# A change to a kernel

A Trainium2 kernel in raw Bass. Each change is traced through the code before it is run; then its result is given, and at the end why.

## The inputs

From the reference program:

~~~python
D_MODEL = 1024
BATCH = 1
SEQ = 256
DEPTH = 4
N_MIXERS = 3
N_A = (DEPTH + 2) // 3
N_B = (DEPTH + 1) // 3
N_C = DEPTH // 3
N_HEADS = 16
HEAD_DIM = D_MODEL // N_HEADS
D_FF = ((8 * D_MODEL // 3 + 127) // 128) * 128
ROPE_THETA = 500000.0
ROT_DIM = HEAD_DIM // 4
Q_BLOCK = 128
EPS = 1e-6
NEG = -1e30
MOBA_BLOCK = 256
MOBA_TOPK = 3
MOBA_Q_CHUNK = 32
MLA_Q_RANK = 384
MLA_KV_RANK = 256
MLA_NOPE = 64
MLA_ROPE = 32
MLA_V = 64
MLA_IN = MLA_Q_RANK + MLA_KV_RANK + MLA_ROPE
DEPTH_2 = 2
H_A = 4
DH_A = 64
W_A = H_A * 2 * DH_A
ROPE_THETA_2 = 10000.0
H_B = 8
N_B_2 = 64
W_B = H_B * N_B_2
R_W = 64
R_A = 64
R_G = 160
RWKV_LN_EPS = 64e-5
H_C = 4
DK_C = 128
DV_C = 128
W_C = H_C * DK_C
HGRN_CHUNK = 32
D_FF_2 = 2816
N_MOD = 9
P_A = 3 * W_A
P_B = 3 * W_B + R_W + R_A + R_G
P_C = 4 * W_C
P_G = 3 * D_MODEL
P_TOTAL = P_A + P_B + P_C + P_G
_drawn_inputs = setup_inputs
def setup_inputs(seed=0):
    out = dict(first_inputs(seed))
    for name, value in second_inputs(seed + 1).items():
        if name != "x":
            out[name + "_2"] = value
    return out
def setup_inputs(seed=0):
    import zlib
    import numpy as np
    out = dict(_drawn_inputs(seed))
    spreads = {}
    factors = {'norm_ffn1': 3.247,
     'norm_ffn2': 3.848,
     'mla_q_norm': 8.0,
     'mla_kv_norm': 8.0,
     'final_norm': 2.759,
     'norm_w_2': 6.021,
     'qk_norm_w_2': 22.105,
     'lambda_qk_2': 5.908,
     'subln_w_2': 200.0,
     'rwkv_w2_2': 4.087,
     'rwkv_a0_2': 8.0,
     'rwkv_k_k_2': 200.0,
     'rwkv_k_a_2': 4.399,
     'rwkv_ln_w_2': 200.0,
     'rwkv_ln_b_2': 200.0,
     'hgrn_lower_bounds_2': 8.0,
     'hgrn_norm_w_2': 37.126}
    for name, (base, spread) in spreads.items():
        noise = np.random.default_rng([zlib.crc32(name.encode()), seed]).standard_normal(out[name].shape)
        drawn = base * np.exp(spread * noise) if base else spread * noise
        out[name] = __import__('jax').numpy.asarray(drawn.astype(out[name].dtype))
    for name, factor in factors.items():
        out[name] = (out[name] * factor).astype(out[name].dtype)
    return out
~~~

## The kernel

This version passes the check below. Parts that the changes do not touch are left out, as marked.

~~~python
import math
from contextlib import ExitStack
import numpy as np
import concourse.bass as bass
from concourse import mybir
F32 = mybir.dt.float32
F32R = mybir.dt.float32r
I32 = mybir.dt.int32
ALU = mybir.AluOpType
ACT = mybir.ActivationFunctionType
AX = mybir.AxisListType
P = 128
D = 1024
KC = D // P
SEQ = 256
# ... lines 16 to 25 left out
N_PAIRS = N_HEADS // 2
# ... lines 27 to 46 left out
LEVELS = [1, 2, 4, 8, 16, 32, 64]
# ... lines 48 to 57 left out
MOD_ROWS = N_MOD * KC
VEC_ROWS = [VEC_1_ROWS, VEC_2_ROWS, VEC_2_ROWS, MOD_ROWS, MOD_ROWS]
DMA = 16
# ... lines 61 to 68 left out
    def half(self, per, add=0):
        fixed = per * (self.s // 2) + add
        return fixed if self.j is None else fixed + self.j * per
    def plus(self, k):
        return Step(self.s + k, self.j)
# ... lines 74 to 78 left out
        self.sem, self.first, self.order = sem, {}, []
# ... lines 80 to 83 left out
    def at(self, layer, name, k=0):
        return self.sem, layer * len(self.order) + self.first[name] + k
# ... lines 86 to 92 left out
        self.ffn = 0
        self.even = 0
        self.odd = 0
# ... lines 96 to 100 left out
        self.mod = 0
# ... lines 102 to 109 left out
        self.diff = 0
        self.scaled = 0
        self.landed = [0, 0]
        self.first = 0
        self.rows = 0
# ... lines 115 to 122 left out
def run_steps(engine, total, head, tail, step):
    for k in range(head):
        step(k, None)
    if total > head + tail:
        with engine.Fori(0, (total - head - tail) // 2) as j:
            for k in (head, head + 1):
                step(k, j)
    for k in range(total - tail, total):
        step(k, None)
def program(nc, A, out):
    ctx = ExitStack()
    with ctx:
        def sb(name, shape, dt=F32):
            return ctx.enter_context(nc.sbuf_tensor(name, shape, dt))
        def sem(name):
            return ctx.enter_context(nc.semaphore(name))
        bank = [ctx.enter_context(nc.psum_tensor(f"bank{i}", [P, 512], F32)) for i in range(8)]
        proj_ps = bank[0:2]
        turn_ps = bank[2]
        down_ps = bank[3:7]
        aux_ps = bank[7]
        whole = ExitStack()
        def sb_whole(name, shape):
            return whole.enter_context(nc.sbuf_tensor(name, shape, F32))
        wproj = [sb_whole(f"wproj{i}", [P, KC * 512]) for i in range(2)]
# ... lines 148 to 151 left out
        arena = sb_whole("arena", [P, ARENA])
        whole.close()
        hybrid_parts = ExitStack()
        def sb_hybrid(name, shape):
            return hybrid_parts.enter_context(nc.sbuf_tensor(name, shape, F32))
# ... lines 157 to 163 left out
        sb_hybrid("hybrid_under_gates", [P, GATES_AT - 2 * BC * SEQ - 2 * KC * 512])
# ... lines 165 to 170 stand in the diff
        wdown_lo = [sb(f"wdown_lo{i}", [P, 2, D]) for i in range(2)]
# ... lines 172 to 241 left out
        modcol = sb("modcol", [P, DEPTH_2, MOD_ROWS])
# ... lines 243 to 310 left out
        f_in = [[sem(f"ffn_in{odd}_{half}") for half in range(2)] for odd in range(2)]
# ... lines 312 to 335 left out
        ident_ready, rest_in = sem("ident_ready"), sem("rest_in")
# ... lines 337 to 342 stand in the diff
        head_ss, head_rs = sem("head_ss"), sem("head_rs")
# ... lines 344 to 347 left out
        rw_v = Events(sem("rwkv_vector"), ("kk_sq", 1), ("rk", 1), ("expo", 1), ("scaled", 1),
# ... lines 349 to 360 left out
        n_lv = len(LEVELS) + 1
        hg_abs, hg_ln = Events(sem("hgrn_abs"), ("abs", 1)), Events(sem("hgrn_ln"), ("ln", 1))
        hb_abs, hb_ln = Events(sem("hgrn_abs_lb"), ("abs", 1)), Events(sem("hgrn_ln_lb"), ("ln", 1))
        hg_ex = Events(sem("hgrn_exp"), ("ex", n_lv))
        hg_x = Events(sem("hgrn_x"), ("x", n_lv))
        hg_upd = Events(sem("hgrn_upd"), ("upd", n_lv))
        hg_acc = Events(sem("hgrn_acc"), ("acc", n_lv + 1))
        hg_s = Events(sem("hgrn_s"), ("s", n_lv + 1))
        hg_o = Events(sem("hgrn_o"), ("o", n_lv + 1))
# ... lines 370 to 372 left out
        hg_in = Events(sem("hgrn_in"), ("in", 1))
# ... lines 374 to 380 stand in the diff
            return x.rearrange("p c s -> p (c s)").rearrange("p (g h j) -> p g h j", h=2, j=m)
# ... lines 382 to 388 left out
        def _(pool):
# ... lines 390 to 532 left out
        def _(sp):
# ... lines 534 to 537 left out
            def ffn(gate, up, down, lead, after=None, small=None):
                def columns(f, w, d, gate=gate, up=up, dst=None, behind_ffn=True):
                    if dst is None:
                        if behind_ffn:
                            sp.wait_ge(rest_read, d.n(1, -1))
                        else:
                            room(w)
                        dst = wproj[w.odd][:, :]
                    dst = dst.rearrange("p (c n) -> p c n", c=KC)
                    for half in range(2):
                        rows = slice(half * BC, (half + 1) * BC)
                        for k, src in enumerate((gate, up)):
                            sp.dma_start(dst[:, rows, k * FFB:(k + 1) * FFB],
                                         src.rearrange("(c p) n -> p c n", p=P)[:, rows, bass.ds(f.n(FFB), FFB)]
                                         ).then_inc(f_in[d.odd][half], DMA)
                def rows(f, d):
                    if d.s >= 2:
                        sp.wait_ge(ff_down, d.n(1, -1))
                    sp.dma_start(wdown[d.odd][:], down.rearrange("(f c p) n -> f p c n", p=P, c=2)[
                        bass.ds(f.n(), 1)].rearrange("f p c n -> (f p) c n")).then_inc(d_in[d.odd], DMA)
                if lead:
                    columns(Step(0), Step(n.load), Step(n.ffn),
                            dst=early[1 - n.load % 2] if n.load else None, behind_ffn=False)
                def load(f, w, d):
                    columns(f.plus(1), w.plus(1), d.plus(1), behind_ffn=f.j is not None or f.s > 0 or not lead)
                    rows(f, d)
                    if small is not None and f.j is None and f.s == 0:
                        small()
                run_steps(sp, FF_STEPS - 1, 2, 0, lambda k, j:
                          load(Step(k, j), Step(n.load + k, j), Step(n.ffn + k, j)))
                if after is not None:
                    columns(Step(0), Step(n.load + FF_STEPS), Step(n.ffn + FF_STEPS), *after)
                rows(Step(FF_STEPS - 1), Step(n.ffn + FF_STEPS - 1))
                n.load += FF_STEPS
                n.ffn += FF_STEPS
# ... lines 573 to 581 left out
            def heads_mla(w_uq, w_ukv):
                def load(i, w):
                    room(w)
                    buf = wproj[w.odd]
                    sp.dma_start(buf[:, 0:576].rearrange("p (c n) -> p c n", c=3),
                                 w_uq.rearrange("(c p) n -> p c n", p=P)[:, :, bass.ds(i.n(192), 192)]
                                 ).then_inc(w_in[w.odd], DMA)
                    sp.dma_start(buf[:, 576:1088].rearrange("p (c n) -> p c n", c=2),
                                 w_ukv.rearrange("(c p) n -> p c n", p=P)[:, :, bass.ds(i.n(256), 256)]
                                 ).then_inc(w_in[w.odd], DMA)
                run_steps(sp, N_PAIRS, 0, 0, lambda k, j: load(Step(k, j), Step(n.load + k, j)))
                n.load += N_PAIRS
            def linear(w, blocks):
                kc = w.shape[0] // P
                for lo, width in blocks:
# ... lines 597 to 601 left out
                    for a, b in ((0, mid), (mid, kc)):
                        sp.dma_start(dst[:, a:b], src[:, a:b, lo:lo + width]).then_inc(w_in[st.odd], DMA)
                    n.load += 1
            def gate_block(l, b, w, lo):
# ... lines 606 to 619 stand in the diff
                return A[name][l, :, 0:D_FF], A[name][l, :, D_FF:]
            def gate_up_2(l, k):
                return A["ffn_w_gate_2"][l, k], A["ffn_w_up_2"][l, k]
            def small_loads():
                def row(i, at, vector):
                    rows = vector.shape[0] // P
                    sp.dma_start(vec_row[at:at + rows, i, :],
                                 vector.rearrange("(r f) -> r f", f=P)).then_inc(rest_in, DMA)
                sp.wait_ge(ident_ready, 1)
                for l in range(DEPTH_2):
                    whole = 14 * P
                    row(1 + l, VEC_2["mu"], A["rwkv_mu_2"][l, 0:whole])
                    sp.dma_start(vec_row[VEC_2["mu"] + 14:VEC_2["mu"] + 15, 1 + l, 0:P_B - whole],
                                  A["rwkv_mu_2"][l:l + 1, whole:P_B]).then_inc(rest_in, DMA)
# ... lines 634 to 642 left out
                with nc.allow_non_contiguous_dma("256 positions, once"):
                    sp.dma_start(pos_i[:, :], A["positions_2"].rearrange("b (t p) -> p (b t)", p=P)).then_inc(const_in, DMA)
                sp.dma_start(grow[:, :], A["final_norm"].rearrange("(a d) -> a d", a=1).broadcast_to([P, D])).then_inc(const_in, DMA)
# ... lines 646 to 680 left out
        def _(pe):
            n = Counts()
            def turn(kc):
                for g in range((kc + 1) // 2):
                    if g % 2 == 0:
                        ps, done, copied, k = turn_ps, tr_even, ev_even, n.even
                        n.even += 1
                    else:
                        ps, done, copied, k = aux_ps, tr_odd, ev_odd, n.odd
# ... lines 690 to 701 left out
            def turn_x(t, scaled):
                if scaled:
                    n.scaled += 1
                    pe.wait_ge(nm_scaled, n.scaled)
                elif n.hidden == 0:
                    pe.wait_ge(x_in, DMA)
                else:
                    pe.wait_ge(hid_ready, 2 * n.hidden - 1 + t)
                src = tok if scaled else hid
                for h in range(2):
                    for c in range(BC):
                        cols = slice((BC * h + c) * P, (BC * h + c + 1) * P)
                        last = nc.tensor.transpose(down_ps[2 * t + h][:, c * P:(c + 1) * P], src[:, t, cols],
                                                   ident[:, :])
                    last.then_inc(x_turned, 1)
# ... lines 717 to 729 left out
            def split_product(ps, lhsT, rhs, first, final):
                (a, a_lo), (b, b_lo) = lhsT, rhs
# ... lines 732 to 738 stand in the diff
                    lo, hi = (b[w.odd][:, :].rearrange("p (c n) -> p c n", c=KC) for b in (wproj_lo, wproj_hi))
# ... lines 740 to 818 left out
                n.hidden += 1
# ... lines 820 to 826 stand in the diff
                    then()
                down(last, False, True, (1,))
                if then is not None and scaled:
                    then()
# ... lines 831 to 841 left out
            def attend(kind, mid=None):
# ... lines 843 to 864 left out
                def turn_pair(i):
                    if kind == "sb":
                        pe.wait_ge(at_ev, i.n(2, 2))
                    else:
                        pe.wait_ge(at_prep, i.n(1, 1 - n.sb))
                    if i.s >= 1:
                        pe.wait_ge(at_turned, i.n())
                    if heads_cat:
                        for hd in range(2):
                            ps = (turn_ps, down_ps[2])[hd]
                            for s in range(2):
                                for t in range(NT):
                                    at = (s * NT + t) * P
                                    last = nc.tensor.transpose(ps[0:dk, at:at + P], cat[:, t, 2 * s + hd, :],
                                                               ident[:, :])
                    else:
                        for s in range(2):
                            for t in range(NT):
                                at = (s * NT + t) * P
                                last = nc.tensor.transpose(turn_ps[:, at:at + P],
                                                           pair_qkv(kind, i, n.pair)[:, t, s * P:(s + 1) * P],
                                                           ident[:, :])
                    last.then_inc(at_turn, 1)
                def scores(i, hd):
                    if hd == 0:
                        pe.wait_ge(at_turned, i.n(1, 1))
                    if i.s >= 1:
                        pe.wait_ge(at_l, i.n(2, -1 + hd))
                    if heads_cat:
                        m = qkT[0:dk, hd]
                    else:
                        m = qkT[DH * hd:DH * (hd + 1), 0]
                    for t in range(NT):
                        last = nc.tensor.matmul(down_ps[hd][:, t * SEQ:(t + 1) * SEQ], m[:, t * P:(t + 1) * P],
                                                m[:, SEQ:2 * SEQ], start=True, stop=True)
                    last.then_inc(at_s, 1)
# ... lines 901 to 924 left out
                def next_scores(i):
                    turn_pair(i)
                    scores(i, 0)
                    scores(i, 1)
# ... lines 929 to 941 left out
                def out_chunks(t, chunks):
                    w = Step(n.load + pairs)
                    if t == 0:
                        pe.wait_ge(w_in[w.odd], DMA * (n.landed[w.odd] + (2 if kind == "mla" else 3) * pairs // 2 + 2))
# ... lines 946 to 949 left out
                def hgrn_queries(half):
                    w = Step(n.load + pairs)
                    if half == 0:
                        pe.wait_ge(w_in[w.odd], DMA * (n.landed[w.odd] + 3 * pairs // 2 + 2))
                        pe.wait_ge(at_ev, Step(n.pair + pairs - 1).n(2, 2))
                    slot = wproj[w.odd][:, :].rearrange("p (c n) -> p c n", c=KC)
                    for q in range(2 * half, 2 * half + 2):
                        for c in range(KC):
                            last = nc.tensor.matmul(proj_ps[half][:, (q % 2) * SEQ:(q % 2 + 1) * SEQ],
# ... lines 959 to 964 stand in the diff
                        project_pair(i.plus(ahead), w.plus(ahead), 0)
                    if k and kind != "diff":
                        turn_outputs(i.plus(-1))
                    if k + ahead < pairs:
# ... lines 969 to 975 stand in the diff
                    elif more and kind == "diff":
                        turn_pair(i.plus(1))
                        if k == pairs - 2:
# ... lines 979 to 982 left out
                    elif more:
                        turn_probs(i, 0)
                        turn_probs(i, 1)
# ... lines 986 to 991 stand in the diff
# ... lines 992 to 999 left out
                pairs = 4 if kind == "diff" else N_PAIRS
# ... lines 1001 to 1009 left out
# ... lines 1010 to 1016 stand in the diff
                n.pair += pairs
                n.loaded(pairs, 2 if kind == "mla" else 3)
                if kind == "diff":
# ... lines 1020 to 1036 left out
            def mla():
# ... lines 1038 to 1041 left out
                pe.wait_ge(nm_scaled, n.scaled + 2)
# ... lines 1043 to 1046 left out
            def project_f(blocks, banks=proj_ps, free=False):
                for b, (lo, width) in enumerate(blocks):
                    w = Step(n.load)
                    slot = wproj[w.odd][:, 0:KC * width].rearrange("p (c n) -> p c n", c=KC)
                    for half in range(2):
# ... lines 1052 to 1062 left out
                                    slot[:, c, q * P:q * P + m], xT[:, c, :], start=(c == 0), stop=(c == KC - 1))
# ... lines 1064 to 1076 stand in the diff
                    pe.wait_ge(rows_taken, n.rows)
                for c in range(BC):
                    at = (3 * k + 2) * KC + BC * half + c
                    last = nc.tensor.matmul(aux_ps[:, c * P:(c + 1) * P], modcol[:, l, at:at + 1].broadcast_to([P, P]),
# ... lines 1081 to 1089 left out
            def rwkv(l):
# ... lines 1091 to 1196 left out
                for t in range(NT):
# ... lines 1198 to 1223 left out
                    if t == 0:
                        for c in range(BC):
# ... lines 1226 to 1228 left out
                            last = nc.tensor.matmul(down_ps[0][:, cols], kb_tok[:, 1, cols], u_neg[:, cols],
                                                    start=False, stop=True)
                        last.then_inc(*rw_pe.next("state"))
            def split_linear(l, b, x, w_x, kc, mid=None):
# ... lines 1233 to 1239 stand in the diff
                            half = c // (kc // 2)
                            if (of_x, of_w) == ("hi", "hi"):
                                pe.wait_ge(hy_hi, 2 * (HYB * l + b) + 1 + half)
                            elif of_w == "lo":
                                pe.wait_ge(hy_lo, 2 * (HYB * l + b) + 1 + half)
# ... lines 1245 to 1255 left out
                products(1, "hi", "lo", True, False).then_inc(hy_read, 1)
# ... lines 1257 to 1329 left out
            def turn_vectors():
                pe.wait_ge(masks_ready, 1)
                pe.wait_ge(rest_in, REST_DMAS * DMA)
# ... lines 1333 to 1337 left out
            pe.wait_ge(vec_in, VEC_DMAS * DMA)
            nc.tensor.transpose(turn_ps[:, 0:VEC_1_ROWS], vec_row[0:VEC_1_ROWS, 0, :],
# ... lines 1340 to 1352 stand in the diff
                n.small += SMALL_DMAS * DMA
                ffn(True, lambda: turn_x(0, True), {0: (l, 0, 0), 1: (l, 0, 1), 2: (l, 1, 0), 9: (l, 1, 1)})
                pe.wait_ge(rows_taken, n.rows)
# ... lines 1356 to 1358 left out
        def _(act):
            n = Counts()
            def square(t, final=False):
                if n.hidden == 0:
                    act.wait_ge(x_in, DMA)
# ... lines 1364 to 1399 left out
            def ffn(scaled, lead, ffn_next, final=False, besides={}):
                def step(k, st, w):
                    if k == FF_STEPS - 1:
                        round_rows(st)
                    for t in range(NT):
                        if k == 0:
                            round_columns(st.plus(1), w.plus(1), parts=[t])
                        act.wait_ge(proj_done, w.n(2, 1 + t))
                        if st.s >= 1:
                            act.wait_ge(ff_act, st.n(2, -1 + t))
                        if k == 0 and not scaled:
                            act.wait_ge(rstd_ready, n.rstd - 1 + t)
                        nc.scalar.activation(gate_sb[:, t, :], proj_ps[t][:, 0:FFB], ACT.Silu,
                                             scale=1.0 if scaled else rstd[:, t:t + 1]).then_inc(ff_silu, 1)
                    if k < FF_STEPS - 1:
                        round_rows(st)
                    act.wait_ge(ff_turn, st.n(1, 1))
                    if st.s >= 2:
                        act.wait_ge(ff_down, st.n(1, -1))
                    nc.scalar.copy(rounded(actT_hi[st.odd][:, :]), turn_ps[:, :]).then_inc(ff_copied, 1)
                    if k + 2 < FF_STEPS or k + 2 == FF_STEPS and ffn_next:
                        round_columns(st.plus(2), w.plus(2))
                    if k in besides:
                        besides[k]()
                if lead and n.ffn:
                    round_columns(Step(n.ffn), Step(n.load), early[1 - n.load % 2])
                for t in range(NT):
                    if scaled:
                        square(t)
                        if final:
                            square(t, True)
                        round_x(t)
                    else:
                        if t == 0 and n.ffn == 0:
                            round_columns(Step(n.ffn), Step(n.load), parts=[0])
                        round_x(t)
                        if t == 0 and n.ffn == 0:
                            round_columns(Step(n.ffn), Step(n.load), parts=[1])
                        square(t)
                n.rstd += 2
                if lead and n.ffn:
                    act.wait_ge(cols_lo, 2 * n.ffn + 2)
                run_steps(act, FF_STEPS, 3, 2, lambda k, j: step(k, Step(n.ffn + k, j), Step(n.load + k, j)))
                n.ffn += FF_STEPS
                n.load += FF_STEPS
# ... lines 1445 to 1576 left out
            def rwkv(l):
# ... lines 1578 to 1624 left out
                nc.scalar.copy(kb_tok[:, 1], down_ps[3][:, :]).then_inc(*rw_act.next("kb_c"))
# ... lines 1626 to 1630 left out
                for s in range(4 * LV):
                    if 3 <= s < 4 * (LV - 1) + 3:
                        act.wait_ge(*inv_turned.at(l, "turn", s - 3))
                        nc.scalar.copy(inv[(s - 3) % 4].rearrange("p q n -> p (q n)"),
                                       down_ps[2 + (s - 3) % 2][:, :]).then_inc(*inv_copied.next("copy"))
# ... lines 1636 to 1643 left out
            def round_block(l, b, halves=range(2)):
                st = Step(n.load + b)
                kc = BC if b % 2 and b < 12 else KC
# ... lines 1647 to 1655 stand in the diff
                flat = "p c s -> p (c s)"
# ... lines 1657 to 1668 left out
                for i, m in enumerate(LEVELS + [P]):
# ... lines 1670 to 1679 left out
                    if i == 1:
                        for half in range(2):
                            chunks = slice(half * BC, (half + 1) * BC)
# ... lines 1683 to 1694 left out
            def hybrid(l):
# ... lines 1696 to 1718 left out
                for g in range(4):
                    ps, done, seen = ((turn_ps, tr_even, n.even), (aux_ps, tr_odd, n.odd))[g % 2]
# ... lines 1721 to 1791 left out
        def _(v):
# ... lines 1793 to 1849 left out
            def copy_even(kc, gain=None, bias=None, dst=xT):
                for g in range(0, (kc + 1) // 2, 2):
                    v.wait_ge(tr_even, n.even + 1)
                    for c in range(2 * g, min(2 * g + 2, kc)):
# ... lines 1854 to 1856 left out
                        elif bias is None:
                            last = V.tensor_scalar(dst[:, c, :], src, gain(c), None, ALU.mult)
                        else:
                            last = V.tensor_scalar(dst[:, c, :], src, gain(c), bias(c), ALU.mult, ALU.add)
# ... lines 1861 to 1867 stand in the diff
                        v.wait_ge(ff_silu, st.n(2, 1 + t))
# ... lines 1869 to 1886 left out
                    if k in rows:
                        take_row(*rows[k])
                    if k == FF_STEPS - 1 and layer is not None:
                        layer_scalars(layer)
# ... lines 1891 to 1898 stand in the diff
                            last = mod_columns(l)
# ... lines 1900 to 1933 left out
            def attend(kind, layer=None):
# ... lines 1935 to 2046 left out
                pairs = 4 if kind == "diff" else N_PAIRS
                ahead = 2 if kind == "diff" else 1
                for k in range(ahead):
# ... lines 2050 to 2055 stand in the diff
                    n.sb += pairs
            def add_linear(blocks, then, gated=False):
# ... lines 2058 to 2082 left out
            def mla(then):
# ... lines 2084 to 2101 left out
                out_proj(KC, then)
            def final_norm(t):
                n.rstd += 1
# ... lines 2105 to 2116 stand in the diff
                cols = modcol[:, l].rearrange("p (a b) -> p a b", a=3)
# ... lines 2118 to 2121 left out
            def take_row(k, half):
                n.rows += 1
                v.wait_ge(rows_made, n.rows)
                V.tensor_copy(modrow[:, k, half * 512:(half + 1) * 512], aux_ps[:, :]).then_inc(rows_taken, 1)
# ... lines 2126 to 2226 left out
                v.sem_inc(*rw_v.next("scaled"))
# ... lines 2228 to 2287 left out
                v.drain()
# ... lines 2289 to 2295 stand in the diff
                    V.tensor_tensor(rounded(rest[:, chunks, :]), raw[:, chunks, :], block_hi(b)[:, chunks, :],
                                    ALU.subtract).then_inc(hy_lo, 1)
            def hgrn(l):
# ... lines 2299 to 2309 left out
                def take(i):
# ... lines 2311 to 2314 left out
                    else:
                        m = ident[:, :] if i == 0 else lvl[:, i - 1, :]
                        if i >= 2:
                            v.wait_ge(*hg_o.at(l, "o", i - 2))
# ... lines 2319 to 2341 left out
                for half in range(2):
                    chunks = slice(half * BC, (half + 1) * BC)
# ... lines 2344 to 2375 left out
            def hybrid(l, then):
# ... lines 2377 to 2380 left out
                for i in range(3):
                    for h, (lo, width) in enumerate(WO_BLOCKS):
                        b = 4 * i + 2 * h
# ... lines 2384 to 2393 stand in the diff
                            sum_at = tok[:, t, lo:lo + width]
                            if i == 0:
                                V.tensor_tensor(sum_at, proj_ps[t][:, :], gate[:, t, :], ALU.mult).then_inc(ln_ev, 1)
                            else:
# ... lines 2398 to 2410 stand in the diff
                    V.tensor_tensor(rounded(x_lo[:, 2 * g:2 * g + 2, :]), ps[:, :].rearrange("p (c s) -> p c s", c=2),
# ... lines 2412 to 2421 left out
            def take_vectors():
# ... lines 2423 to 2456 left out
            def terms():
# ... lines 2458 to 2462 left out
            def term_sums():
# ... lines 2464 to 2490 left out
            enter_ffn(0, gained(0), False, True)
# ... lines 2492 to 2498 stand in the diff
                    v.wait_ge(trig_ready, 1)
# ... lines 2500 to 2508 left out
                if l < DEPTH - 1:
                    ffn(True, lambda: enter_ffn(0, gained(3 * l + 3), False),
                        behind={0: positions, 1: turns, 2: remainders, 9: angles, 10: bounds} if l == 0 else {})
# ... lines 2512 to 2527 left out
ARENA = 20224
# ... lines 2529 to 2531 left out
# ... lines 2532 to 2537 stand in the diff
REST_DMAS = DEPTH_2 * 15
# ... lines 2539 to 2544 stand in the diff
def _two_pi_parts():
    parts, rest = [], 2 * math.pi
# ... lines 2547 to 2580 left out
~~~

## The check

Each version is built for the chip and then run in the instruction-level simulator with its race detector on. The run must end, and the outputs must be finite and agree with the reference within bounds. A version can fail by a data race, a semaphore race, a deadlock, NaN or inf, wrong values, a read of memory that it has not written, or a refusal by the build. The simulator fills memory that was never written with NaN and refuses most reads of bytes that still belong to an earlier tile.

## Change 1, to the kernel above

~~~diff
--- before.py
+++ after.py
@@ -165,6 +165,16 @@
         gate_hi, branch_hi = sb_hybrid("gate_hi", [P, KC, 512]), sb_hybrid("branch_hi", [P, BC, 512])
         o_hi = [sb_hybrid(f"o_hi{i}", [P, BC, SEQ]) for i in range(2)] + [last_o_hi]
         hybrid_parts.close()
+        other_gates = ExitStack()
+        other_gates.enter_context(nc.sbuf_tensor("under_other_gates", [P, 2 * KC * 512 + 4 * KC * SEQ + OTHER_GATES_AT],
+                                                 F32))
+        other_gate_lo = other_gates.enter_context(nc.sbuf_tensor("other_gate_lo", [P, KC * 512], F32))
+        other_gates.close()
+        other_gate = arena[:, OTHER_GATES_AT:OTHER_GATES_AT + KC * 512]
+        def raw_and_lo(b, odd):
+            if b in (2, 6, 10):
+                return other_gate, other_gate_lo
+            return wproj[odd], wproj_lo[odd]
         def block_hi(b):
             return w_out_hi[b - 12] if b >= 12 else (gate_hi, branch_hi)[b % 2]
         wproj_lo = [sb(f"wproj_lo{i}", [P, KC * 512]) for i in range(2)]
@@ -337,6 +347,7 @@
         lam_terms, lam_exp = sem("lam_terms"), sem("lam_exp")
         cond_ready = sem("cond_ready")
         mod_in = [sem("mod_in0"), sem("mod_in1")]
+        mod_begun = sem("mod_begun")
         mod_read, mod_added, mod_summed, mod_taken = (sem(x) for x in ("mod_read", "mod_added", "mod_summed", "mod_taken"))
         columns_ready, rows_made, rows_taken = sem("columns_ready"), sem("rows_made"), sem("rows_taken")
         final_ready = sem("final_ready")
@@ -374,7 +385,13 @@
         low_d, low_s = sem("low_d"), sem("low_s")
         y_ready = sem("y_ready")
         hy_hi, hy_lo, hy_read = sem("hybrid_hi"), sem("hybrid_lo"), sem("hybrid_rest_read")
-        hy_in = [[sem(f"hybrid_in{odd}_{half}") for half in range(2)] for odd in range(2)]
+        hy_in = [[sem(f"hybrid_in{which}_{half}") for half in range(2)] for which in range(3)]
+        def hybrid_landed(l, b):
+            if b in (2, 6, 10):
+                return 2, DMA * (3 * l + (b - 2) // 4 + 1)
+            if b % 2:
+                return 1, DMA * (HYB // 2 * l + b // 2 + 1)
+            return 0, DMA * (4 * l + b // 4 + 1)
         parts_hi = Events(sem("parts_hi"), ("x", 2), ("o0", 1), ("o1", 1), ("o2", 2), ("y", 4))
         parts_lo = Events(sem("parts_lo"), ("x", 2), ("o0", 1), ("o1", 1), ("o2", 2), ("y", 4))
         def halves(x, m):
@@ -606,14 +623,16 @@
                 st = Step(n.load)
                 if b < 2:
                     room(st)
+                elif b == 2:
+                    sp.wait_ge(*hg_o.at(l, "o", n_lv - 1))
                 else:
-                    sp.wait_ge(hy_read, HYB * l + b - 1)
+                    sp.wait_ge(hy_read, HYB * l + (b - 1 if b % 2 else b - 3))
                 kc = w.shape[0] // P
-                dst = wproj[st.odd][:, 0:kc * 512].rearrange("p (c n) -> p c n", c=kc)
+                dst = raw_and_lo(b, st.odd)[0][:, 0:kc * 512].rearrange("p (c n) -> p c n", c=kc)
                 src = w.rearrange("(c p) n -> p c n", p=P)
                 for half in range(2):
                     chunks = slice(half * kc // 2, (half + 1) * kc // 2)
-                    sp.dma_start(dst[:, chunks], src[:, chunks, lo:lo + 512]).then_inc(hy_in[b % 2][half], DMA)
+                    sp.dma_start(dst[:, chunks], src[:, chunks, lo:lo + 512]).then_inc(hy_in[hybrid_landed(l, b)[0]][half], DMA)
                 n.load += 1
             sp.dma_start(hid[:], A["x"].rearrange("b (t p) d -> p (b t) d", p=P)).then_inc(x_in, DMA)
             def gate_up_1(name, l):
@@ -732,7 +751,7 @@
                 nc.tensor.matmul(ps, rounded(a_lo), rounded(b), start=first, stop=False, skip_group_check=True)
                 nc.tensor.matmul(ps, rounded(a), rounded(b_lo), start=False, stop=False, skip_group_check=True)
                 return nc.tensor.matmul(ps, rounded(a), rounded(b), start=False, stop=final, skip_group_check=True)
-            def ffn(scaled, then=None, rows={}, besides=None):
+            def ffn(scaled, then=None, rows={}, besides=None, sums=MOD_COLS):
                 def gate_up(st, w, t, mid=None, entering=False):
                     if st.s >= 1:
                         pe.wait_ge(ff_act, st.n(2, -1 + t))
@@ -820,7 +839,7 @@
                 down(last.plus(-1), False, False, (0,))
                 turn_act(last)
                 if not scaled:
-                    mod_sums(aux_ps)
+                    mod_sums(aux_ps, range(sums))
                 down(last, False, True, (0,))
                 down(last.plus(-1), False, False, (1,))
                 if then is not None and not scaled:
@@ -959,6 +978,9 @@
                                                     slot[:, c, q * P:(q + 1) * P], xT[:, c, :], start=(c == 0),
                                                     stop=(c == KC - 1))
                     last.then_inc(proj_done, 1)
+                def sums_between(k):
+                    if kind != "diff" and k < 5:
+                        mod_sums(down_ps[3][:, 384:384 + MOD_COLS], range(MOD_FIRST + 2 * k, MOD_FIRST + 2 * k + 2))
                 def pair(i, w, k):
                     more = k != pairs - 1
                     if k + ahead < pairs:
@@ -969,7 +991,10 @@
                         project_pair(i.plus(ahead), w.plus(ahead), 1)
                     if more and kind == "sb":
                         turn_probs(i, 0)
-                        next_scores(i.plus(1))
+                        turn_pair(i.plus(1))
+                        sums_between(k)
+                        scores(i.plus(1), 0)
+                        scores(i.plus(1), 1)
                         turn_probs(i, 1)
                         values(i, 0)
                         values(i, 1)
@@ -986,6 +1011,7 @@
                         values(i, 0)
                         turn_pair(i.plus(1))
                         values(i, 1)
+                        sums_between(k)
                         scores(i.plus(1), 0)
                         scores(i.plus(1), 1)
                     elif kind == "diff":
@@ -1010,7 +1036,7 @@
                 for t in range(NT if ahead > 1 else 0):
                     project_pair(Step(n.pair + 1), Step(n.load + 1), t)
                 next_scores(Step(n.pair))
-                run_steps(pe, pairs, 2, 2, lambda k, j:
+                run_steps(pe, pairs, 2 if kind == "diff" else pairs, 2 if kind == "diff" else 0, lambda k, j:
                           pair(Step(n.pair + k, j), Step(n.load + k, j), k))
                 if kind != "diff":
                     turn_outputs(Step(n.pair + pairs - 1))
@@ -1064,13 +1090,17 @@
                         last.then_inc(proj_done, 1)
                     n.loaded(1, 2)
                     n.lin += 1
-            def mod_sums(ps):
-                pe.wait_ge(mod_added, n.mod + 1)
-                for j in range(MOD_COLS):
+            def mod_sums(ps, columns=range(MOD_COLS)):
+                if columns[0] == 0:
+                    pe.wait_ge(mod_added, n.mod + 1)
+                for j in columns:
                     last = nc.tensor.matmul(ps[:, j:j + 1], mod_acc[j // 2][:, j % 2 * P:(j % 2 + 1) * P], ones[:, 0:1],
                                             start=True, stop=True)
-                last.then_inc(mod_summed, 1)
-                n.mod += 1
+                if columns[-1] == MOD_COLS - 1:
+                    last.then_inc(mod_summed, 1)
+                    n.mod += 1
+                elif columns[0] == 0:
+                    last.then_inc(mod_begun, 1)
             def mod_row(l, k, half):
                 pe.wait_ge(columns_ready, 1)
                 if n.rows:
@@ -1233,7 +1263,7 @@
                 w = Step(n.load)
                 x_of = dict(zip(("hi", "lo"), x))
                 w_of = {"hi": block_hi(b),
-                        "lo": wproj_lo[w.odd][:, 0:kc * 512].rearrange("p (c n) -> p c n", c=kc)}
+                        "lo": raw_and_lo(b, w.odd)[1][:, 0:kc * 512].rearrange("p (c n) -> p c n", c=kc)}
                 def products(t, of_x, of_w, start, stop):
                     for c in range(kc):
                         if t == 0 and c % (kc // 2) == 0:
@@ -1340,13 +1370,14 @@
                                 ident[0:VEC_1_ROWS, 0:VEC_1_ROWS]).then_inc(vec_turned, 1)
             turn_x(0, False)
             for l in range(DEPTH):
-                ffn(False, lambda: turn_x(0, False), besides=turn_vectors if l == 0 else None)
-                pe.wait_ge(mod_taken, n.mod)
+                ffn(False, lambda: turn_x(0, False), besides=turn_vectors if l == 0 else None, sums=MOD_FIRST)
+                pe.wait_ge(mod_taken, 3 * l + 1)
                 if l % 3 == 2:
                     mla()
                 else:
                     attend("sb" if l % 3 == 0 else "moba", lambda: turn_x(1, False))
                     out_proj(KC)
+                pe.wait_ge(mod_taken, 3 * l + 2)
                 ffn(False, (lambda: turn_x(0, False)) if l < DEPTH - 1 else None)
             turn_x(0, True)
             for l in range(DEPTH_2):
@@ -1647,9 +1678,10 @@
                 if 2 < b < 12 and b % 2:
                     act.wait_ge(proj_done, 2 * (n.load + b - 2) + 2)
                 for half in halves:
-                    act.wait_ge(hy_in[b % 2][half], DMA * (HYB // 2 * l + b // 2 + 1))
+                    which, count = hybrid_landed(l, b)
+                    act.wait_ge(hy_in[which][half], count)
                     chunks = slice(half * kc // 2, (half + 1) * kc // 2)
-                    src = wproj[st.odd][:, 0:kc * 512].rearrange("p (c n) -> p c n", c=kc)
+                    src = raw_and_lo(b, st.odd)[0][:, 0:kc * 512].rearrange("p (c n) -> p c n", c=kc)
                     nc.scalar.copy(rounded(block_hi(b)[:, chunks, :]), src[:, chunks, :]).then_inc(hy_hi, 1)
             def hgrn(l):
                 w, b_at = VEC_2["ln_w"], VEC_2["ln_b"]
@@ -1861,7 +1893,7 @@
                     last.then_inc(ev_even, 1)
                     n.even += 1
                 n.odd += (kc + 1) // 2 // 2
-            def ffn(ffn_next, then, row=None, rows={}, layer=None, behind={}):
+            def ffn(ffn_next, then, row=None, rows={}, layer=None, behind={}, begun=None):
                 scaled = row is not None
                 def step(k, st, w):
                     for t in range(NT):
@@ -1891,8 +1923,13 @@
                 run_steps(v, FF_STEPS, 3, 2, lambda k, j: step(k, Step(n.ffn + k, j), Step(n.load + k, j)))
                 n.ffn += FF_STEPS
                 n.load += FF_STEPS
-                if not scaled:
-                    mod_take(aux_ps)
+                if not scaled and begun is not None:
+                    v.wait_ge(mod_begun, begun)
+                    mod_take(aux_ps, 0, MOD_FIRST)
+                elif not scaled:
+                    v.wait_ge(mod_summed, n.mod + 1)
+                    mod_take(aux_ps, 0, MOD_COLS)
+                    n.mod += 1
                     if n.mod == MOD_PARTS:
                         v.drain()
                         for l in range(DEPTH_2):
@@ -2050,6 +2087,10 @@
                     v.drain()
                     prepare(Step(n.pair + k))
                 run_steps(v, pairs, 2, 2, lambda k, j: pair(Step(n.pair + k, j), Step(n.sb + k, j), Step(k, j), k))
+                if kind != "diff":
+                    v.wait_ge(mod_summed, n.mod + 1)
+                    mod_take(down_ps[3][:, 384:384 + MOD_COLS], MOD_FIRST, MOD_COLS)
+                    n.mod += 1
                 n.pair += pairs
                 n.load += pairs
                 if kind == "sb":
@@ -2105,12 +2146,10 @@
                 v.wait_ge(rstd_ready, n.rstd)
                 V.scalar_tensor_tensor(hid[:, t, :], hid[:, t, :], rstd[:, t:t + 1], grow[:, :], ALU.mult,
                                        ALU.mult).then_inc(final_ready, 1)
-            def mod_take(ps):
-                i = n.mod
-                v.wait_ge(mod_summed, i + 1)
-                V.tensor_copy(modcol[:].rearrange("p a b -> p (a b)")[:, i * MOD_COLS:(i + 1) * MOD_COLS],
-                              ps[:, 0:MOD_COLS]).then_inc(mod_taken, 1)
-                n.mod += 1
+            def mod_take(ps, a, b):
+                at = n.mod * MOD_COLS
+                V.tensor_copy(modcol[:].rearrange("p a b -> p (a b)")[:, at + a:at + b],
+                              ps[:, a:b]).then_inc(mod_taken, 1)
             def mod_columns(l):
                 V.tensor_tensor(modcol[:, l], modcol[:, l], vec[:, 3 + l, 0:MOD_ROWS], ALU.add)
                 v.drain()
@@ -2289,7 +2328,7 @@
             def rest_of_block(l, b, halves=range(2)):
                 kc = BC if b % 2 and b < 12 else KC
                 odd = (n.gates + b) % 2
-                raw, rest = (x[odd][:, 0:kc * 512].rearrange("p (c n) -> p c n", c=kc) for x in (wproj, wproj_lo))
+                raw, rest = (x[:, 0:kc * 512].rearrange("p (c n) -> p c n", c=kc) for x in raw_and_lo(b, odd))
                 for half in halves:
                     v.wait_ge(hy_hi, 2 * (HYB * l + b) + 1 + half)
                     chunks = slice(half * kc // 2, (half + 1) * kc // 2)
@@ -2384,10 +2423,6 @@
                         n.load += 1
                         n.lin += 1
                         for t in range(NT):
-                            if b < 10:
-                                rest_of_block(l, b + 2, [t])
-                            elif t == 1:
-                                rest_of_block(l, 12, [0])
                             if t == 0:
                                 v.wait_ge(ln_ev, 2 * n.lin)
                             v.wait_ge(proj_done, 2 * n.load + 1 + t)
@@ -2398,13 +2433,15 @@
                                 V.tensor_tensor(gate[:, t, :], proj_ps[t][:, :], gate[:, t, :], ALU.mult)
                                 v.drain()
                                 V.tensor_tensor(sum_at, sum_at, gate[:, t, :], ALU.add).then_inc(ln_ev, 1)
+                            if b < 10:
+                                rest_of_block(l, b + 2, [t])
                         n.load += 1
                         n.lin += 1
                         if b < 10:
                             rest_of_block(l, b + 3)
                 v.drain()
                 v.sem_inc(y_ready, 1)
-                rest_of_block(l, 12, [1])
+                rest_of_block(l, 12)
                 for g in range(4):
                     ps, copied = ((turn_ps, ev_even), (aux_ps, ev_odd))[g % 2]
                     v.wait_ge(*parts_hi.at(l, "y", g))
@@ -2492,7 +2529,7 @@
             for l in range(DEPTH):
                 enter_ffn(1, gained(3 * l), False, l == 0)
                 ffn(False, lambda: enter_mix(0, gained(3 * l + 1), False),
-                    behind={1: take_vectors, 2: terms, 9: term_sums} if l == 0 else {})
+                    behind={1: take_vectors, 2: terms, 9: term_sums} if l == 0 else {}, begun=l + 1)
                 enter_mix(1, gained(3 * l + 1), False)
                 if l == 1:
                     v.wait_ge(low_s, 2)
@@ -2532,6 +2569,7 @@
 HGRN_BLOCKS = [(P_A + P_B + i * 512, 512) for i in range(4)]
 HYB = 14
 GATES_AT = 11776
+OTHER_GATES_AT = 5120
 MLA_BLOCKS = [(0, 512), (512, MLA_IN - 512)]
 CONST_DMAS = 5
 VEC_DMAS = 3 + 4
@@ -2539,6 +2577,7 @@
 SMALL_DMAS = 4
 MOD_PARTS = 2 * DEPTH
 MOD_TILES = DEPTH_2 * N_MOD * D // 256 // MOD_PARTS
+MOD_FIRST = 8
 MOD_COLS = DEPTH_2 * MOD_ROWS // MOD_PARTS
 ROUND = 1.5 * 2.0 ** 23
 PI_DOWN = float(np.nextafter(np.float32(math.pi), np.float32(0)))
~~~

### Trace

1. Hunks in order.
- Names: `other_gate` is arena columns 5120..9216, with `other_gate_lo` behind a 21504-column filler. `raw_and_lo` sends blocks 2, 6, 10 there.
- Semaphores: `mod_begun`; a third pair in `hy_in`; `hybrid_landed` gives (set, count).
- SP `gate_block`: new waits for b == 2 and for even b, plus new destinations.
- PE `ffn`: `sums` limits `mod_sums` on `aux_ps`.
- PE `attend`: `sums_between` writes columns of `down_ps[3][:, 384:402]`, and the pairs of the kinds other than "diff" are now unrolled too.
- PE `mod_sums` takes a column range; `split_linear` reads the new lo; `mod_taken` waits become 3l+1 and 3l+2.
- ACT `round_block`: new wait and source.
- Vector: `mod_take(ps, a, b)` is called in `ffn` and `attend`; `rest_of_block` uses the new pair and moves in `hybrid`.
- Constants: `OTHER_GATES_AT`, `MOD_FIRST`.

2. Does the lo tile sit where it should? `whole` opens with `wproj` (2 x 4096 columns) and closes before `wproj_lo` is taken, so `wproj_lo` reuses the `wproj` addresses: the subtraction into `rest` is in place. The filler is 8192 + 8192 + 5120. If lines 148 to 151 hold 8192 columns, `other_gate_lo` starts at arena column 5120, exactly on `other_gate`. Same-index elementwise subtraction, as for the other blocks. Those lines are left out, but the filler's terms `2 * KC * 512 + 4 * KC * SEQ` fit that layout.

3. Which hybrid tile shares 5120..9216? `hybrid_under_gates` has 11776 - 2048 - 8192 = 1536 columns, so tiles of 2048 and 8192 columns precede it; the 8192 suit the two `w_out_hi` tiles. `gate_hi`, `branch_hi` and the first two `o_hi` then take 11776..19968, inside 20224. With one 1024-column tile first, `w_out_hi[1]` is exactly 5120..9216. The order stands on left-out lines. Under that reading block 10 must be finished before block 13 is rounded. SP waits for `hy_read` of 14l+12 before loading block 13, so blocks 0..11 have had their lo read, and ACT waits for block 13 to land. That order is closed by the `b - 1 if b % 2` arm.

4. Slot reuse, layer 0. b=4 waits for 1: block 0 read, same `wproj` slot. b=6 waits for 3: block 2 read. b=8 waits for 5: block 4. b=10 waits for 7: block 6. b=12 waits for 9: block 8. Odd b=3 waits for 2, so block 1 is read; b=13 was covered. Every slot is released by its own previous user. The lo is made in place after `hy_hi`, so a lo read also implies that the raw read is over.

5. Landing counts. Set 2: blocks 2, 6, 10 give 1, 2, 3 per layer, base 3l. Set 0: 0, 4, 8, 12 give 1..4, base 4l. Set 1: b//2+1 gives 1..7, base 7l. Each half has its own semaphore, and the next load of a set waits for the previous block to be read. The Trainium skill's DMA page warns that two DMAs in flight on one semaphore can satisfy a wait early; here no two of one set overlap.

6. Is `gate_hi` overwritten early, now that block b+2 lands sooner? Even b has no `proj_done` wait in `round_block`. Before, b=4's load needed `hy_read` 3 (block 2's rest read); now it needs only 1. `products(1, "hi", "lo", True, False)` opens the t=1 sum, so hi is still read after `hy_read`, and that count never protected `gate_hi` fully. The protection must be ACT's in-order gate activation on `proj_done` before the next rounding; those ACT lines (1696 to 1718) are left out. This stays a possible race, not a shown one.

7. First load of `other_gate`: SP waits for `hg_o.at(l, "o", n_lv - 1)`, event 7 of 0..8. Could event 8 still use 5120..9216? The HGRN buffers' places are left out; nothing printed puts one there. Unclosed but unsupported.

8. Vector order in `hybrid`. For b=0, t=0: it waits for `proj_done` of block 1, then runs `rest_of_block(2, [0])`; t=1 likewise, then block 3. PE's block 1 needs only lo counts of blocks 0 and 1, so no cycle appears. `hy_lo` still rises in block order. For b=10 no rest follows; after `y_ready` all of block 12 is made, before the wait for parts "y". Its former second half stood there too, and needed `hy_hi` for both halves before that same wait. No new circular wait.

9. Modulation columns: `MOD_COLS` is 2*72/8 = 18. The first part is 0..8; k=0 adds 8, 9; k=2 adds 12, 13; k=4 adds 16, 17 and raises `mod_summed`. Eight pairs have `more` true for k up to 6. Vector copies at+0..8, then at+8..18 with the same `n.mod`, then counts it. The second `ffn` takes all 18. `mod_taken` rises three times a layer if `mla` runs `attend`, as its kind tests suggest: waits of 3l+1 and 3l+2 match. After four layers `n.mod` is 8, in the branch that builds the columns.

10. `mod_begun` rises once a layer, and vector waits for l+1 before reading `aux_ps`; PE waits for 3l+1 before leaving the first `ffn`. Same bank, ordered both ways.

11. Bank 6 in `attend`. Scores use down 0 and 1; turns use `turn_ps` and down 2. Who uses down 3? `turn_probs` is left out; a causal head needs three 128-column blocks, 0..384, which would leave 384 free. In "sb" the sums come before `turn_probs(i, 1)` and after the previous `values(i, 1)`, a consumer of that head's evacuated probabilities; in the other kinds they follow `values(i, 1)`. `start=True` clears bits for the bank, not data, as the Trainium skill's PSUM page states, and no open accumulation there is shown.

12. The final copy reads bank 6 after vector's last pair. PE may then run `turn_outputs` and the output projection; their banks are left out. `turn_x(1)` rewrites down 3 only after a later `hid_ready` from vector, in queue order behind the copy.

13. `mod_acc` must live until k=4. Its writer on Pool is left out; if it waits for `mod_summed`, the later increment protects the data. It could also hold Pool longer; whether `attend` needs Pool meanwhile is not printed.

14. Unrolled PE: head = 8, tail = 0, no loop, no second tail; `sums_between(k)` gets plain integers. The f32 matmul operands are as before.

15. Weighing: every printed count agrees, and the reuse waits match the new slots. The riskiest access is the load of block 2 into the arena, closed as far as printed by `sp.wait_ge(*hg_o.at(l, "o", n_lv - 1))`. If something fails, a race there or in bank 6 would be met first. The forecast is a pass.

Verdict before the run: it passes the check (chance of passing: 70 in 100).

### Result

The version passed the check. It also gave the right result on a Trainium2 chip.

## Why change 1 passed

A near version failed with a semaphore race:

~~~text
SemaphoreRace: SP (I-2377) increments semaphore 206:hybrid_in0_0 from 32 to 48 and is not ordered after Activation (I-19435)'s wait for it >= 32, which can be met by SP (I-2371) (incremented it to 32) and also by this update: on hardware the wait may pass after either.
~~~

From that version to this one (the hunks that bear on the fault; 16 others are left out):

~~~diff
--- before.py
+++ after.py
@@ -385,5 +386,11 @@
         y_ready = sem("y_ready")
         hy_hi, hy_lo, hy_read = sem("hybrid_hi"), sem("hybrid_lo"), sem("hybrid_rest_read")
-        hy_in = [[sem(f"hybrid_in{odd}_{half}") for half in range(2)] for odd in range(2)]
+        hy_in = [[sem(f"hybrid_in{which}_{half}") for half in range(2)] for which in range(3)]
+        def hybrid_landed(l, b):
+            if b in (2, 6, 10):
+                return 2, DMA * (3 * l + (b - 2) // 4 + 1)
+            if b % 2:
+                return 1, DMA * (HYB // 2 * l + b // 2 + 1)
+            return 0, DMA * (4 * l + b // 4 + 1)
         parts_hi = Events(sem("parts_hi"), ("x", 2), ("o0", 1), ("o1", 1), ("o2", 2), ("y", 4))
         parts_lo = Events(sem("parts_lo"), ("x", 2), ("o0", 1), ("o1", 1), ("o2", 2), ("y", 4))
@@ -626,5 +633,5 @@
                 for half in range(2):
                     chunks = slice(half * kc // 2, (half + 1) * kc // 2)
-                    sp.dma_start(dst[:, chunks], src[:, chunks, lo:lo + 512]).then_inc(hy_in[b % 2][half], DMA)
+                    sp.dma_start(dst[:, chunks], src[:, chunks, lo:lo + 512]).then_inc(hy_in[hybrid_landed(l, b)[0]][half], DMA)
                 n.load += 1
             sp.dma_start(hid[:], A["x"].rearrange("b (t p) d -> p (b t) d", p=P)).then_inc(x_in, DMA)
@@ -1360,4 +1378,5 @@
                     attend("sb" if l % 3 == 0 else "moba", lambda: turn_x(1, False))
                     out_proj(KC)
+                pe.wait_ge(mod_taken, 3 * l + 2)
                 ffn(False, (lambda: turn_x(0, False)) if l < DEPTH - 1 else None)
             turn_x(0, True)
~~~

The easiest place to break is the landing count for hybrid weight blocks. Change 1 relaxes the load of an even block to `b - 3`: block 4 starts after `hy_read` 1, which only says that block 0 was read. Block 2 may still be landing, and ACT may not yet have passed its wait for it.

The near version kept `hy_in[b % 2][half]`. Its wait in ACT is not printed, but the first kernel's count `DMA * (HYB // 2 * l + b // 2 + 1)` gives block 2 the message's 32. Block 2's wait was for 32 and block 4's load raised the same semaphore from 32 to 48. That matches "increments semaphore 206:hybrid_in0_0 from 32 to 48"; by increments of 16 in block order, the pair is blocks 2 and 4 of layer 0, first half.

Here `hybrid_landed` puts blocks 2, 6, 10 on set 2 and 0, 4, 8, 12 on set 0. Block 4's load now follows block 0's chain: ACT's wait for 16, `hy_hi`, PE's products, `hy_read` 1. Block 6 waits for `hy_read` 3, which includes block 2. Each increment is ordered after the wait before it in its set. The deciding rule comes from the message; the DMA page's "One semaphore per in-flight slot, not one per stream" agrees.

The trace in hindsight. The forecast was right. Steps 4 and 5 decided it: each set's next load waits until its previous block was read. Step 15 ranked another access as the riskiest, though the near version broke on the landing semaphores.

Step 10 is false in "before leaving the first `ffn`": `pe.wait_ge(mod_taken, 3 * l + 1)` stands after that call and before `mla()` or `attend`.

Steps 2, 3, 6, 7, 9, 11, 12 and 13 rested on left-out lines or a guess: the arena layout, the `gate_hi` protection, the HGRN buffers, whether `mla` runs `attend`, the probability columns, the output banks and Pool's writes to `mod_acc`. The checker run raised no fault at those doubts; the chip gave the right result, which does not prove each order.

To carry over. When a change lets a load start before the previous load on its semaphore has been waited for, recount which increments can meet each wait; give each buffer slot in flight its own semaphore, and check that the new load's increment is ordered after the consumer's wait in that set, or after the increments which that wait counts.
